# A change to a kernel

A Trainium2 kernel in raw Bass. Each change is traced through the code before it is run; then its result is given, and at the end why.

## The inputs

From the reference program:

~~~python
D_MODEL = 1024
BATCH = 1
SEQ = 1024
DEPTH = 2
N_MEM = 256
HEAD_DIM = 64
N_DIL_HEADS = 12
DIL_WIDTH = N_DIL_HEADS * HEAD_DIM
DIL_PATTERNS = ((128, 1), (512, 4), (2048, 16))
BLOCK = 128
N_SGU_GROUPS = 12
SGU_GROUP_DIM = 64
SGU_WIDTH = N_SGU_GROUPS * SGU_GROUP_DIM
CHUNK = 128
N_MEM_HEADS = 4
MEM_WIDTH = N_MEM_HEADS * HEAD_DIM
MIX_WIDTH = DIL_WIDTH + MEM_WIDTH
D_FF = ((-(-8 * D_MODEL // 3) + 255) // 256) * 256
DN_ALPHA = (2 * DEPTH) ** 0.25
DN_BETA = (8 * DEPTH) ** -0.25
N_A = (DEPTH + 1) // 2
N_B = DEPTH // 2
IN_A = 3 * DIL_WIDTH + MEM_WIDTH
IN_B = 2 * SGU_WIDTH + MEM_WIDTH
LN_EPS = 1e-5
kernel_name = "hybrid_dilated_gmlp_memory_deepnorm"
_drawn_inputs = setup_inputs
def setup_inputs(seed: int = 0) -> dict:
    key = jax.random.key(seed)
    ks = jax.random.split(key, 18)
    f32 = jnp.float32
    D = D_MODEL
    def nrm(k, shape, scale):
        return jax.random.normal(k, shape, f32) * scale
    return {
        "x": nrm(ks[0], (BATCH, SEQ, D), 1.0),
        "mem": nrm(ks[1], (BATCH, N_MEM, D), 1.0),
        "a_w_in": nrm(ks[2], (N_A, D, IN_A), D ** -0.5),
        "b_w_in": nrm(ks[3], (N_B, D, IN_B), D ** -0.5),
        "sgu_ln_g": 1.0 + nrm(ks[4], (N_B, SGU_WIDTH), 0.02),
        "sgu_ln_b": nrm(ks[5], (N_B, SGU_WIDTH), 0.02),
        "sgu_w_s": nrm(ks[6], (N_B, N_SGU_GROUPS, CHUNK, CHUNK), CHUNK ** -0.5),
        "sgu_b_s": 1.0 + nrm(ks[7], (N_B, N_SGU_GROUPS, CHUNK), 0.02),
        "w_mem_kv": nrm(ks[8], (DEPTH, D, 2 * MEM_WIDTH), D ** -0.5),
        "w_out": nrm(ks[9], (DEPTH, MIX_WIDTH, D), DN_BETA * MIX_WIDTH ** -0.5),
        "ln_mix_g": 1.0 + nrm(ks[10], (DEPTH, D), 0.02),
        "ln_mix_b": nrm(ks[11], (DEPTH, D), 0.02),
        "w_gate": nrm(ks[12], (DEPTH, D, D_FF), D ** -0.5),
        "w_up": nrm(ks[13], (DEPTH, D, D_FF), D ** -0.5),
        "w_down": nrm(ks[14], (DEPTH, D_FF, D), DN_BETA * D_FF ** -0.5),
        "ln_ffn_g": 1.0 + nrm(ks[15], (DEPTH, D), 0.02),
        "ln_ffn_b": nrm(ks[16], (DEPTH, D), 0.02),
    }
def setup_inputs(seed=0):
    import zlib
    import numpy as np
    out = dict(_drawn_inputs(seed))
    spreads = {}
    factors = {}
    for name, (base, spread) in spreads.items():
        noise = np.random.default_rng([zlib.crc32(name.encode()), seed]).standard_normal(out[name].shape)
        drawn = base * np.exp(spread * noise) if base else spread * noise
        out[name] = __import__('jax').numpy.asarray(drawn.astype(out[name].dtype))
    for name, factor in factors.items():
        out[name] = (out[name] * factor).astype(out[name].dtype)
    return out
~~~

## The kernel

This version passes the check below. Parts that the changes do not touch are left out, as marked.

~~~python
import numpy as np
import concourse.bass as bass
import concourse.mybir as mybir
F32 = mybir.dt.float32
F32R = mybir.dt.float32r
ALU = mybir.AluOpType
ACT = mybir.ActivationFunctionType
P = 128
S = 1024
D = 1024
M = 256
HD = 64
NT = S // P
KT = D // P
DIL_W = 768
MEM_W = 256
NDP = DIL_W // P
NMP = MEM_W // P
FF = 2816
NG = DIL_W // HD
NCH = FF // (2 * P)
ALPHA = float((2 * 2) ** 0.25)
EPS = 1e-5
PATTERNS = ((128, 1), (512, 4), (2048, 16))
UNIT = 1024
WS = 6
RS = 2
QSCALE = HD ** -0.5
U_MEM = (0, 98)
U_DIL = 6
U_V, U_U = 104, 110
U_OUT = (24, 116)
U_FFN = (32, 124)
U_END = 190
KB = 1024
A_XTH, A_XTL, A_XR = 0, 32 * KB, 64 * KB
A_WH, A_WL, A_RAW = 96 * KB, 120 * KB, 144 * KB
A_MV, A_MO, A_X = 152 * KB, 176 * KB, 184 * KB
A_SMALL = 206 * KB
def tables():
    d = (np.arange(P)[:, None] - np.arange(S)[None, :] + (S - P)).astype(np.int64)
    count = np.zeros(d.shape, np.int64)
    for window, dil in PATTERNS:
        count += (d >= 0) & (d <= window) & (d % dil == 0)
    slopes = np.exp2(-8.0 * (np.arange(NG) + 1.0) / NG).astype(np.float32)
    bias = np.where(count > 0, np.log(np.maximum(count, 1)) - slopes[:, None, None].astype(np.float64) * d, -1e30)
    return bias.astype(np.float32), np.eye(P, dtype=np.float32)
def build(nc, a, out):
    base = -(-nc.sbuf_base // 64) * 64
    def at(name, shape, dt, off):
        return nc.alloc_sbuf_tensor_at(name, shape, dt, offset=base + off)
    sems = {}
    def sem(name):
        if name not in sems:
            sems[name] = nc.alloc_semaphore(name)
        return sems[name]
    XTh = at("XTh", [P, KT, S], F32R, A_XTH)
    XTl = at("XTl", [P, KT, S], F32R, A_XTL)
    XR = at("XR", [P, NT, D], F32, A_XR)
    Wh = at("Wh", [P, WS, UNIT], F32R, A_WH)
    Wl = at("Wl", [P, WS, UNIT], F32R, A_WL)
    raw = at("raw", [P, RS, UNIT], F32, A_RAW)
    PTh = at("PTh", [P, 2, 4, 2, P], F32R, A_WH + 12 * KB)
    Kh = at("Kh", [P, S], F32R, A_WH + 20 * KB)
    PTl = at("PTl", [P, 2, 4, 2, P], F32R, A_WL + 12 * KB)
    Kl = at("Kl", [P, S], F32R, A_WL + 20 * KB)
    mixT = at("mixT", [P, NDP, S], F32, A_MV)
    MO = at("MO", [P, NMP, S], F32, A_MO)
    memTh = at("memTh", [P, KT, M], F32R, A_MV)
    memTl = at("memTl", [P, KT, M], F32R, A_MV + 8 * KB)
    memraw = at("memraw", [P, 2, D], F32, A_MV + 16 * KB)
    class MemBuf:
        Qh = at("mQh", [P, 2, S], F32R, A_X)
        Ql = at("mQl", [P, 2, S], F32R, A_X + 8 * KB)
        Vh = at("mVh", [P, 2, 192], F32R, A_MV + 16 * KB)
        Vl = at("mVl", [P, 2, 192], F32R, A_MV + 16 * KB + 1536)
        Pb = at("mP", [P, 3, M], F32, A_MV + 19 * KB)
        vT = at("mvT", [P, M], F32, A_MV + 22 * KB)
        RB = at("mRB", [P, 2, 2, HD], F32, A_WH + 21 * KB)
        RSb = at("mRS", [P, 2 * P], F32, A_X + 16 * KB)
        zero = at("mzero", [P, M], F32, A_WH + 22 * KB)
    class DilBuf:
        Qh = at("dQh", [P, 2, S], F32R, A_XR)
        Ql = at("dQl", [P, 2, S], F32R, A_XR + 8 * KB)
        Vh = at("dVh", [P, NT, 192], F32R, A_XR + 16 * KB)
        Vl = at("dVl", [P, NT, 192], F32R, A_XR + 22 * KB)
        RB = at("dRB", [P, 2, 2, HD], F32, A_XR + 28 * KB)
        RSb = at("dRS", [P, 2 * P], F32, A_XR + 29 * KB)
        Pb = at("dP", [P, 3, S], F32, A_X)
        B = at("dB", [P, 2, S], F32, A_X + 12 * KB)
        vT = at("dvT", [P, S], F32, A_X + 8 * KB)
    gb = at("gb", [P, 2, D], F32, A_X)
    g_mem = at("g_mem", [P, 1, D], F32, A_MO + 4 * KB)
    b_mem = at("b_mem", [P, 1, D], F32, A_X + 18 * KB)
    fbuf = at("fbuf", [P, 3, 512], F32, A_X + 8 * KB)
    hidh = at("hidh", [P, 2, S], F32R, A_MV)
    hidl = at("hidl", [P, 2, S], F32R, A_MV + 8 * KB)
    silu = at("silu", [P, 2, 512], F32, A_MO)
    hid = at("hid", [P, 2, 512], F32, A_MO + 4 * KB)
    V = at("V", [P, NT, DIL_W], F32, A_MV)
    WSh = at("WSh", [P, NG, P], F32R, A_X)
    WSl = at("WSl", [P, NG, P], F32R, A_X + 6 * KB)
    wsraw = at("wsraw", [P, NG, P], F32, A_X + 12 * KB)
    sgb = at("sgb", [P, 2, DIL_W], F32, A_X + 12 * KB)
    VSh = at("VSh", [P, 2, NT, HD], F32R, A_X + 12 * KB)
    VSl = at("VSl", [P, 2, NT, HD], F32R, A_X + 16 * KB)
    ub = at("ub", [P, 2, M], F32, A_X + 20 * KB)
    small_at = [A_SMALL]
    def small(name, shape):
        n = 4 * int(np.prod(shape[1:]))
        t = at(name, shape, F32, small_at[0])
        small_at[0] += -(-n // 32) * 32
        return t
    ident = small("ident", [P, P])
    mneg = small("mneg", [P, 16])
    den = small("den", [P, 16])
    rden = small("rden", [P, 16])
    st = small("st", [P, NT, 3, 6])
    mv = small("mv", [P, NT, 2])
    rstd = small("rstd", [P, NT])
    nmr = small("nmr", [P, NT])
    bst = small("bst", [P, NG])
    gcol = small("gcol", [P, 2, KT])
    eps = small("eps", [P, 1])
    zcol = small("zcol", [P, 1])
    tick = small("tick", [P, 16])
    ps = nc.alloc_psum_tensor("ps", [P, 8 * 512], F32)
    def bank(b, n=512, off=0):
        return ps[:, 512 * b + off:512 * b + off + n]
    def cols(w, c0):
        return w[:, bass.ds(c0, P)].rearrange("(k p) c -> p k c", p=P)
    def load(sp, u, src):
        if not (isinstance(u, int) and u < RS):
            sp.wait_ge(split_done, u - RS + 1)
        slot = load.turn % RS
        load.turn += 1
        dst = raw[:, slot, :]
        if len(src.shape) == 3:
            dst = dst.rearrange("p (k c) -> p k c", c=P)
        sp.dma_start(dst, src).then_inc(raw_landed[slot], 16)
    load.turn = 0
    split_done = sem("split_done")
    raw_landed = [sem(f"raw_landed{i}") for i in range(RS)]
    def used(u, c=None):
        for L in range(2):
            v = u - U_MEM[L]
            if 0 <= v < 3 * NMP:
                p = v // 3 + NMP * L
                return (sem("mem_v_proj"), p + 1) if v % 3 == 2 else (sem("mem_qk_proj"), 3 * p + (3, 2)[v % 3])
            v = u - U_OUT[L]
            if 0 <= v < KT:
                return go[L]("product", 16 * (v // 2 + 1))
            v = u - U_FFN[L]
            if 0 <= v < 6 * NCH:
# ... lines 155 to 165 left out
    def slot_of(u):
        if u < U_OUT[0]:
            return u % 3
        if u < U_MEM[1]:
            return u % WS
        return [2, 3, 4, 0, 1, 2][u - U_MEM[1]] if u < U_V else (u - U_V) % WS
    def user_before(u):
        return max((v for v in range(u) if slot_of(v) == slot_of(u)), default=None)
    def split(pool, u, before=None, turn=None, rounds=None, slot=None):
# ... lines 175 to 187 left out
    def three(dst, wh, wl, xh, xl, first, last):
        nc.tensor.matmul(dst, wh, xh, start=first, stop=False)
        nc.tensor.matmul(dst, wh, xl, start=False, stop=False)
        return nc.tensor.matmul(dst, wl, xh, start=False, stop=last)
    def wtile(slot, k):
        return Wh[:, slot, k * P:(k + 1) * P], Wl[:, slot, k * P:(k + 1) * P]
    def rows_in(dst, slot, xh, xl, lo, n):
        for k in range(KT):
            wh, wl = wtile(slot, k)
            mm = three(dst, wh, wl, xh[:, k, lo:lo + n], xl[:, k, lo:lo + n], k == 0, k == KT - 1)
        return mm
    def tile_of(n):
        return 2 * (n // 4) + n % 2, (n // 2) % 2
    def width(kind, n):
        return M if kind == "mem" else P * (tile_of(n)[0] + 1)
    def keytiles(kind, s):
        return 2 if kind == "mem" else 2 * (s // 2) + 2
    def items(kind):
        found = []
        for s in range(8):
            nk = keytiles(kind, s)
            for lo in range(0, nk, 4):
                found.append((s, lo, min(4, nk - lo), lo == 0, lo + 4 >= nk))
        return found
    def item_of(kind, s):
        return max(i for i, it in enumerate(items(kind)) if it[0] == s)
    def blocks(kind, it, i):
        s, lo, nk, _, last = it
        return nk - 1 if kind == "dil" and last and i == 0 else nk
    def pair_names(kind):
        def g(name, value=None):
            s = sem(f"{kind}_{name}")
            return s if value is None else (s, value)
        return g
    def qk_groups(kind):
        if kind == "mem":
            return [("q", 0, 0), ("k", 0, 2), ("q", 1, 1)]
        return [("q", 0, 0), ("q", 1, 1), ("k", 0, 2), ("k", 1, 3)]
    def s_banks(kind, n):
        if kind == "mem" or n < 8:
            return [n % 4], max(0, n - 3)
        return [2 * (n % 2), 2 * (n % 2) + 1], {8: 6, 9: 8}.get(n, n - 1)
    def s_view(kind, n):
        w, b = width(kind, n), s_banks(kind, n)[0][0]
        if w > 512:
            return ps[:, 512 * b:512 * b + 1024].rearrange("p (a c) -> p a c", c=512)[:, :, 0:w // 2]
        return bank(b, w)
    def qk_pe(pe, kind, j, u, slots):
        what, h, b = qk_groups(kind)[j]
        un = "qk".index(what)
        pe.wait_ge(split_done, u + un + 1)
        if what == "k" and kind == "mem":
            mm = rows_in(bank(b, M), slots[un], memTh, memTl, 0, M)
        else:
            mm = rows_in(bank(b), slots[un], XTh, XTl, h * 512, 512)
        mm.then_inc(sem(f"{kind}_qk_proj"), 1)
# ... lines 244 to 273 left out
    def pair_pe(pe, kind, pi, u, slots, fill):
# ... lines 275 to 279 left out
        NI = len(its)
# ... lines 281 to 293 left out
        def turn(i, ab):
            s, lo, nk, first, last = its[i]
            if first:
                pe.wait_ge(*g("probs", pi * 16 + 2 * s + ab + 1))
            if i >= 1:
                pe.wait_ge(*g("pt_low", pi * 2 * NI + 2 * (i - 1) + ab + 1))
            for k in range(blocks(kind, its[i], ab)):
                mm = nc.tensor.transpose(bank(4 + ab, P, k * P),
                                         bf.Pb[:, (2 * s + ab) % 3, (lo + k) * P:(lo + k + 1) * P], ident[:, :])
            mm.then_inc(g("turned"), 1)
        def pv(i):
# ... lines 305 to 307 left out
            if i == 0:
                pe.wait_ge(*g("v_low", (pi + 1) * nh))
            if kind == "dil" and last:
                pe.wait_ge(*g("pt_zero", (pi * 8 + s + 1) * 2))
            if hd == 0 and first and c >= 2:
# ... lines 313 to 325 left out
        def values(h):
            if h == 0:
                pe.wait_ge(split_done, u + 3)
            if kind == "mem":
                mm = rows_in(bank(4, M), slots[2], memTh, memTl, 0, M)
            else:
                mm = rows_in(bank(4 + h), slots[2], XTh, XTl, h * 512, 512)
            mm.then_inc(g("v_proj"), 1)
# ... lines 334 to 347 left out
        for i, (s, lo, nk, first, last) in enumerate(its):
# ... lines 349 to 366 left out
    def pair_act(act, kind, pi, fill):
# ... lines 368 to 372 left out
        NI = len(its)
        def v_copy(h):
            act.wait_ge(*g("v_proj", pi * nh + h + 1))
            n = min(512, Kn)
            nc.scalar.activation(bf.vT[:, h * 512:h * 512 + n], bank(4 + h, n), ACT.Copy).then_inc(g("v_copied"), 1)
        def v_high(j):
            act.wait_ge(*g("v_turned", pi * nh + j + 1))
            m = min(4, Kn // P)
            src = bank(6 + j, m * P).rearrange("p (t a d) -> p t a d", a=2, d=HD)
            for hd in range(2):
                nc.scalar.activation(bf.Vh[:, 4 * j:4 * j + m, 2 * HD * hd:2 * HD * hd + HD],
                                     src[:, :, hd, :], ACT.Copy).then_inc(g("v_high"), 1)
        def exp(n):
            act.wait_ge(*g("logits", pi * 16 + n + 1))
            p = bf.Pb[:, n % 3, 0:width(kind, n)]
            nc.scalar.activation(p, p, ACT.Exp, bias=mneg[:, n:n + 1], scale=-1.0,
                                 accum_out=den[:, n:n + 1]).then_inc(g("probs"), 1)
        def pt_high(i, ab):
            act.wait_ge(*g("turned", pi * 2 * NI + 2 * i + ab + 1))
            if i >= 2:
                act.wait_ge(*g("pv", pi * NI + i - 1))
            k = blocks(kind, its[i], ab)
            if k:
                nc.scalar.activation(PTh[:, i % 2, 0:k, ab, :], bank(4 + ab, k * P).rearrange("p (k q) -> p k q", q=P),
                                     ACT.Copy).then_inc(g("pt_high"), 1)
        def rden_copy(c):
            act.wait_ge(*g("rden_turned", pi * 4 + c + 1))
            nc.scalar.activation(bf.RSb[:, :], bank(6 + c % 2, 256, 256), ACT.Copy).then_inc(g("rden_copied"), 1)
        v_copy(0)
        exp(0)
        if nh == 2:
            v_copy(1)
        exp(1)
        for j in range(nh):
            v_high(j)
        for i, (s, lo, nk, first, last) in enumerate(its):
            pt_high(i, 0)
            if first and last and s < 7:
                exp(2 * s + 2)
            if last and not first and s < 7:
                exp(2 * s + 3)
            pt_high(i, 1)
            if first and not last and s < 7:
                exp(2 * s + 2)
            if first and last and s < 7:
                exp(2 * s + 3)
            if last and s % 2 == 0 and s >= 2:
                rden_copy(s // 2 - 1)
        if fill:
            fill[0]()
        rden_copy(3)
        for f in fill[1:]:
            f()
    def pair_dve(dve, kind, pi, dst, fill, beside=lambda i: None):
        g = pair_names(kind)
        bf = MemBuf if kind == "mem" else DilBuf
        nh = 1 if kind == "mem" else 2
        its = items(kind)
        NI = len(its)
        def v_low(j):
            dve.wait_ge(*g("v_high", (pi * nh + j + 1) * 2))
            m = 2 if kind == "mem" else 4
            src = bank(6 + j, m * P).rearrange("p (t a d) -> p t a d", a=2, d=HD)
            for hd in range(2):
                vs = (slice(None), slice(4 * j, 4 * j + m), slice(2 * HD * hd, 2 * HD * hd + HD))
                ins = nc.vector.tensor_tensor(bf.Vl[vs], src[:, :, hd, :], bf.Vh[vs].bitcast(F32), ALU.subtract)
            ins.then_inc(g("v_low"), 1)
        def logits(n):
            qt, hd = tile_of(n)
            w = width(kind, n)
            dve.wait_ge(*g("scores", pi * 16 + n + 1))
            if n == 2:
                dve.wait_ge(*g("v_turned", (pi + 1) * nh))
            if n >= 3:
                dve.wait_ge(*g("turned", pi * 2 * NI + 2 * item_of(kind, (n - 3) // 2) + (n - 3) % 2 + 1))
            if kind == "dil":
                if n == 0 or n == 2:
                    dve.wait_ge(*g(f"bias_landed{hd}", (pi + 1) * 16))
                bias = bf.B[:, hd, S - P - qt * P:S - P - qt * P + w]
            else:
                bias = bf.zero[:, :]
            nc.vector.memset(tick[:, n:n + 1], 0.0)
            o = bf.Pb[:, n % 3, 0:w]
            if w > 512:
                bias = bias.rearrange("p (a c) -> p a c", a=2)
                o = o.rearrange("p (a c) -> p a c", a=2)
            nc.vector.tensor_tensor_reduce(o, s_view(kind, n), bias, -1.0, 3e38, ALU.add, ALU.min,
                                           mneg[:, n:n + 1]).then_inc(g("logits"), 1)
        def pt_low(i, ab):
            dve.wait_ge(*g("pt_high", pi * 2 * NI + 2 * i + ab + 1))
            k = blocks(kind, its[i], ab)
            nc.vector.tensor_tensor(PTl[:, i % 2, 0:k, ab, :], bank(4 + ab, k * P).rearrange("p (k q) -> p k q", q=P),
                                    PTh[:, i % 2, 0:k, ab, :].bitcast(F32), ALU.subtract).then_inc(g("pt_low"), 1)
        def zero(i):
            if i >= 2:
                dve.wait_ge(*g("pv", pi * NI + i - 1))
            k = its[i][2] - 1
            nc.vector.memset(PTh[:, i % 2, k, 0, :].bitcast(F32), 0.0).then_inc(g("pt_zero"), 1)
            nc.vector.memset(PTl[:, i % 2, k, 0, :].bitcast(F32), 0.0).then_inc(g("pt_zero"), 1)
        def rden_of(c):
            t0 = 4 * c
            dve.wait_ge(*g("probs", pi * 16 + t0 + 4))
            if c >= 1:
                dve.wait_ge(*g("rden_turned", pi * 4 + c))
            nc.vector.reciprocal(rden[:, t0:t0 + 4], den[:, t0:t0 + 4]).then_inc(g("rden"), 1)
            dve.wait_ge(*g("rden", pi * 4 + c + 1))
            src = rden[:, t0:t0 + 4].rearrange("p (h i) -> p i h", h=2).unsqueeze(3).to_broadcast([P, 2, 2, HD])
            nc.vector.tensor_copy(bf.RB[:, :, :, :], src).then_inc(g("rden_wide"), 1)
        def mix(c):
            dve.wait_ge(*g("rden_copied", pi * 4 + c + 1))
            nc.vector.tensor_tensor(dst(pi, c), bank(6 + c % 2, 256), bf.RSb[:, :], ALU.mult).then_inc(g("mixed"), 1)
        logits(0)
        logits(1)
        for j in range(nh):
            v_low(j)
        for i, (s, lo, nk, first, last) in enumerate(its):
            if first and s < 7:
                logits(2 * s + 2)
            if last and not first and s < 7:
                logits(2 * s + 3)
            pt_low(i, 0)
            if first and last and s < 7:
                logits(2 * s + 3)
            if last and kind == "dil":
                zero(i)
            pt_low(i, 1)
            if last and s % 2 == 0 and s >= 2:
                mix(s // 2 - 1)
            if last and s % 2 == 1:
                rden_of(s // 2)
            beside(i)
        if fill:
            fill[0]()
        mix(3)
        for f in fill[1:]:
            f()
    def fills(make, kind):
        return [lambda j=j: make(j) for j in range(len(qk_groups(kind)))]
    def mem_dst(pi, c):
        return MO[:, pi % NMP, c * 256:(c + 1) * 256]
    def dil_dst(pi, c):
        return mixT[:, bass.ds(pi, 1), c * 256:(c + 1) * 256].rearrange("p a c -> p (a c)")
    def turn_pe(pe, g, t, src, nk=KT, bb=0):
        if t >= 2:
            pe.wait_ge(*g("xt_low", t - 1))
        b = bb + 2 * (t % 2)
        for k in range(nk):
            mm = nc.tensor.transpose(bank(b + k // 4, P, (k % 4) * P), src[:, k * P:(k + 1) * P], ident[:, :])
        mm.then_inc(g("xt_turned"), 1)
    def turned(t, nk, bb):
        b = bb + 2 * (t % 2)
        return ps[:, 512 * b:512 * b + nk * P].rearrange("p (k q) -> p k q", q=P)
    def turn_act(act, g, t, nk=KT, bb=0, high=XTh):
        act.wait_ge(*g("xt_turned", t + 1))
        nc.scalar.activation(high[:, 0:nk, t * P:(t + 1) * P], turned(t, nk, bb), ACT.Copy).then_inc(g("xt_high"), 1)
    def turn_dve(dve, g, t, nk=KT, bb=0, high=XTh, low=XTl):
        dve.wait_ge(*g("xt_high", t + 1))
        nc.vector.tensor_tensor(low[:, 0:nk, t * P:(t + 1) * P], turned(t, nk, bb),
                                high[:, 0:nk, t * P:(t + 1) * P].bitcast(F32), ALU.subtract).then_inc(g("xt_low"), 1)
    def acc_pe(pe, g, c, u, lhs, slots, ready, after=None, tiles=range(NT)):
        pe.wait_ge(split_done, u + 2)
        for t in tiles:
            ready(t)
            for h in range(2):
                n = 2 * t + h
                if not (isinstance(c, int) and c * 16 + n < 4):
                    pe.wait_ge(*g("added", c * 16 + n - 3 + g.credit))
                for k in range(2):
                    lh, ll = lhs(k, t)
                    mm = three(bank(4 + n % 4), lh, ll, Wh[:, slots[k], h * 512:(h + 1) * 512],
                               Wl[:, slots[k], h * 512:(h + 1) * 512], k == 0, k == 1)
                mm.then_inc(g("product"), 1)
            if after:
                after(t)
    def acc_dve(dve, g, c, t, scaled=None):
        for h in range(2):
            n = 2 * t + h
            dve.wait_ge(*g("product", c * 16 + n + 1))
            x = XR[:, t, h * 512:(h + 1) * 512]
            if scaled:
                nc.vector.scalar_tensor_tensor(x, x, scaled, bank(4 + n % 4), ALU.mult, ALU.add).then_inc(g("added"), 1)
            else:
                nc.vector.tensor_tensor(x, x, bank(4 + n % 4), ALU.add).then_inc(g("added"), 1)
    def row_bank(g, j):
        if j < KT and g is gf[0]:
            return 4 + j % 4, (j - 4 if j >= 4 else None)
        if j < KT:
            return (j, None) if j < 4 else (2 + j % 2, j - 2)
        return 4 + (j + 2) % 4, (j - 4 if j >= KT + 4 else None)
    def row_turn(pe, g, j, c):
        h, k = j // KT, j % KT
        if k == 0:
            pe.wait_ge(*g("normed", 4 * h + 4))
        if j == KT or (j == 0 and g is gf[0]):
            pe.wait_ge(*g("added", c * 16 + 8 * (h + 1 if g is gf[0] else 2) + g.credit))
        b, before = row_bank(g, j)
        if before is not None:
            pe.wait_ge(*g("affine", before + 1))
        for i in range(4):
            mm = nc.tensor.transpose(bank(b, P, i * P), XR[:, 4 * h + i, k * P:(k + 1) * P], ident[:, :])
        mm.then_inc(g("row_turned"), 1)
    def norm_pe_after(pe, g, c):
        def after(t):
            for j in {6: range(4), 7: (4, 5)}.get(t, ()):
                row_turn(pe, g, j, c)
        return after
    def xt_unit(x, j):
        return x[:, j % KT, 512 * (j // KT):512 * (j // KT) + 512]
    def row_act(act, g, j):
        act.wait_ge(*g("row_turned", j + 1))
        if j == 0:
            act.wait_ge(*g("col_landed", 32))
        if j >= 3:
            act.wait_ge(*g("xt_low", j - 2))
        k = j % KT
        nc.scalar.activation(fbuf[:, j % 3, :], bank(row_bank(g, j)[0]), ACT.Identity, bias=gcol[:, 1, k:k + 1],
                             scale=gcol[:, 0, k:k + 1]).then_inc(g("affine"), 1)
    def row_pool(pool, g, units):
        for j in units:
            pool.wait_ge(*g("affine", j + 1))
            nc.gpsimd.tensor_tensor(xt_unit(XTh, j), fbuf[:, j % 3, :], zcol[:, 0:1].to_broadcast([P, 512]),
                                    ALU.add).then_inc(g("xt_high"), 1)
    def row_dve(dve, g, j):
        dve.wait_ge(*g("xt_high", j + 1))
        nc.vector.tensor_tensor(xt_unit(XTl, j), fbuf[:, j % 3, :], xt_unit(XTh, j).bitcast(F32),
                                ALU.subtract).then_inc(g("xt_low"), 1)
    DVE_GAIN, DVE_SHIFT = (7,), (1, 3, 5, 6, 7)
    def shifted(g, t):
        if g is gf[1] and t in DVE_SHIFT:
            return sem("final_dve"), DVE_SHIFT.index(t) + 1
        n = t if g is not gf[1] else sum(q not in DVE_SHIFT for q in range(t))
        return g("shifted", n + 1)
    UNITS_AT = {5: (0, 1, 2, 3), 6: (4, 5, 6, 7)}
    def norm_dve(dve, g, c, tiles, units=()):
        nself = 3 * tiles[0]
        for t in list(tiles) + [tiles[-1] + 1]:
            if t in tiles:
                acc_dve(dve, g, c, t)
                dve.wait_ge(*g("added", c * 16 + 2 * t + 2 + g.credit))
                for h in range(2):
                    nc.vector.bn_stats(st[:, t, h, :], XR[:, t, h * 512:(h + 1) * 512]).then_inc(g("ln_self"), 1)
                nself += 2
                dve.wait_ge(*g("ln_self", nself))
                nc.vector.bn_aggr(mv[:, t, :], st[:, t, 0:2, :].rearrange("p a b -> p (a b)")).then_inc(g("stats"), 1)
            if t > tiles[0]:
                q = t - 1
                dve.wait_ge(*g("root", t))
                nc.vector.reciprocal(rstd[:, q:q + 1], rstd[:, q:q + 1]).then_inc(g("ln_self"), 1)
                nself += 1
                dve.wait_ge(*g("ln_self", nself))
                nc.vector.tensor_scalar(nmr[:, q:q + 1], mv[:, q, 0:1], rstd[:, q:q + 1], -1.0, ALU.mult,
                                        ALU.mult).then_inc(g("rstd"), 1)
            if t in units:
                for j in units[t]:
                    row_dve(dve, g, j)
    def final_dve(dve, q):
        g = gf[1]
        if q in DVE_GAIN:
            dve.wait_ge(*g("normed", q + 1))
            nc.vector.tensor_tensor(XR[:, q, :], XR[:, q, :], gb[:, 0, :], ALU.mult).then_inc(sem("final_gain"), 1)
            dve.wait_ge(sem("final_gain"), DVE_GAIN.index(q) + 1)
        elif q in DVE_SHIFT:
            dve.wait_ge(*g("gained", q + 1))
        if q in DVE_SHIFT:
            nc.vector.tensor_tensor(XR[:, q, :], XR[:, q, :], gb[:, 1, :], ALU.add).then_inc(sem("final_dve"), 1)
    def norm_act(act, g, tiles, units=()):
        for t in list(tiles) + [tiles[-1] + 1]:
            if t in tiles:
                act.wait_ge(*g("stats", t + 1))
                nc.scalar.activation(rstd[:, t:t + 1], mv[:, t, 1:2], ACT.Sqrt, bias=eps[:, 0:1]).then_inc(g("root"), 1)
            if t > tiles[0]:
                q = t - 1
                act.wait_ge(*g("rstd", t))
                nc.scalar.activation(XR[:, q, :], XR[:, q, :], ACT.Identity, bias=nmr[:, q:q + 1],
                                     scale=rstd[:, q:q + 1]).then_inc(g("normed"), 1)
            if t in units:
                for j in units[t]:
                    row_act(act, g, j)
    def norm_pool(pool, g, tiles, done=0, last=False):
        pool.wait_ge(*g("gb_landed", 32))
        gain, shift = (g_mem[:, 0, :], b_mem[:, 0, :]) if g is gf[0] else (gb[:, 0, :], gb[:, 1, :])
        for n, t in enumerate(tiles, done):
            if last:
                pool.wait_ge(*g("normed", t + 1))
                if t in DVE_GAIN:
                    continue
            else:
                pool.wait_ge(*g("row_turned", KT * (t // 4 + 1)))
            nc.gpsimd.tensor_tensor(XR[:, t, :], XR[:, t, :], gain, ALU.mult).then_inc(g("gained"), 1)
            if last and t in DVE_SHIFT:
                continue
            pool.wait_ge(*g("gained", n + 1))
            nc.gpsimd.tensor_tensor(XR[:, t, :], XR[:, t, :], shift, ALU.add).then_inc(g("shifted"), 1)
    def odd_rows_dve(dve, g, t):
        dve.wait_ge(*g("gb_landed", 32))
        dve.wait_ge(*g("row_turned", KT * (t // 4 + 1)))
        nc.vector.tensor_tensor(XR[:, t, :], XR[:, t, :], gb[:, 0, :], ALU.mult).then_inc(g("odd_gained"), 1)
        dve.wait_ge(*g("odd_gained", t // 2 + 1))
        nc.vector.tensor_tensor(XR[:, t, :], XR[:, t, :], gb[:, 1, :], ALU.add).then_inc(g("odd_shifted"), 1)
    def load_cols(eng, g, gain, shift):
        with nc.allow_non_contiguous_dma(reason="1024 gains and shifts, once"):
            for i, w in enumerate((gain, shift)):
                eng.dma_start(gcol[:, i, :], w.rearrange("(k p) -> p k", p=P)).then_inc(g("col_landed"), 16)
    def load_row(eng, g, w, dst):
        n = w.shape[0]
        eng.dma_start(dst, w.rearrange("(a n) -> a n", a=1).to_broadcast([P, n])).then_inc(g("gb_landed"), 16)
    def load_gb(eng, g, gain, shift, dst):
        load_row(eng, g, gain, dst[:, 0, :])
        load_row(eng, g, shift, dst[:, 1, :])
    class Names:
        def __init__(self, phase, rises=(), layer=0, credit=0):
            self.phase, self.rises, self.layer, self.credit = phase, dict(rises), layer, credit
        def __call__(self, name, value=None):
            s = sem(f"{self.phase}_{name}")
            return s if value is None else (s, value + self.layer * self.rises.get(name, 0))
    NORM = {"row_turned": 2 * KT, "affine": 2 * KT, "xt_high": 2 * KT, "xt_low": 2 * KT, "stats": NT, "root": NT,
            "rstd": NT, "normed": NT, "gained": NT, "shifted": NT, "ln_self": 3 * NT, "gb_landed": 32,
            "col_landed": 32}
    OUT = {**NORM, **{x: NT // 2 for x in ("gained", "shifted", "odd_gained", "odd_shifted")}, "product": 16 * KT // 2, "added": 16 * KT // 2}
    FFN = {**NORM, "product": 16 * NCH, "added": 16 * NCH,
           **{x: 4 * NCH for x in ("gate", "up", "silu", "gated", "hid_high", "hid_low")}}
    gi = Names("in")
    gm = [Names("memory", {"xt_turned": 2, "xt_high": 2, "xt_low": 2}, L) for L in range(2)]
    go = [Names("out", OUT, L) for L in range(2)]
    gf = [Names("ffn", FFN, L, 4) for L in range(2)]
    def ffn_slots(L):
        return [slot_of(U_FFN[L] + j) for j in range(6)]
    def ffn_pe(pe, L, c, first, last):
        g = gf[L]
        sl = ffn_slots(L)
        u = U_FFN[L] + c * 6
        start = 0
        def ready(t):
            if t % 4 == 0:
                pe.wait_ge(*g("hid_low", c * 4 + 2 * (t // 4) + 2 + 2))
        def products(tiles):
            acc_pe(pe, g, c, u + 4, lambda k, t: (hidh[:, k, t * P:(t + 1) * P], hidl[:, k, t * P:(t + 1) * P]),
                   sl[4:6], ready, tiles=tiles)
        if first:
            pe.wait_ge(split_done, u + 2)
            for k in range(KT):
                if k in (3, 4):
                    row_turn(pe, go[L], 3 + k, None)
                pe.wait_ge(*go[L]("xt_low", k + 1))
                for j, name in enumerate(("gate", "up")):
                    mm = three(bank(j), *wtile(sl[j], k), XTh[:, k, 0:512], XTl[:, k, 0:512], k == 0, k == KT - 1)
                    if k == KT - 1:
                        mm.then_inc(g(name), 1)
            start = 1
        for i in range(start, 4):
            h, m = i // 2, i % 2
            if first and i == 2:
                pe.wait_ge(*go[L]("xt_low", 2 * KT))
            if h == 0:
                pe.wait_ge(split_done, u + 2 * m + 2)
            pe.wait_ge(*g("gated", c * 4 + i - 2 + 1 + 2))
            for j, name in enumerate(("gate", "up")):
                for k in range(KT):
                    if first and i == 1 and k == (5, 2)[j]:
                        for q in range(4):
                            row_turn(pe, go[L], KT + 4 * j + q, KT // 2 - 1)
                    if last and L == 0 and (i, j, k) in ((3, 0, 0), (3, 0, 5)):
                        for q in range(4):
                            row_turn(pe, g, 4 * (k > 0) + q, c)
                    mm = three(bank(2 * (i % 2) + j), *wtile(sl[2 * m + j], k), XTh[:, k, h * 512:h * 512 + 512],
                               XTl[:, k, h * 512:h * 512 + 512], k == 0, k == KT - 1)
                mm.then_inc(g(name), 1)
                if last and (i, j) == (2, 0):
                    products(range(4))
        if last and L == 0:
            pe.wait_ge(*g("affine", KT))
        products(range(4, NT) if last else range(NT))
    def ffn_silu(act, L, c, i):
        g = gf[L]
        act.wait_ge(*g("gate", c * 4 + i + 1))
        act.wait_ge(*g("gated", c * 4 + i - 2 + 1 + 2))
        nc.scalar.activation(silu[:, i % 2, :], bank(2 * (i % 2)), ACT.Silu).then_inc(g("silu"), 1)
    def ffn_high(act, L, c, i):
        g = gf[L]
        h, m = i // 2, i % 2
        act.wait_ge(*g("gated", c * 4 + i + 1 + 2))
        nc.scalar.activation(hidh[:, m, h * 512:(h + 1) * 512], hid[:, i % 2, :], ACT.Copy).then_inc(g("hid_high"), 1)
    def ffn_gated(dve, L, c, i):
        g = gf[L]
        dve.wait_ge(*g("silu", c * 4 + i + 1))
        dve.wait_ge(*g("up", c * 4 + i + 1))
        dve.wait_ge(*g("hid_low", c * 4 + i - 2 + 1 + 2))
        nc.vector.tensor_tensor(hid[:, i % 2, :], silu[:, i % 2, :], bank(2 * (i % 2) + 1),
                                ALU.mult).then_inc(g("gated"), 1)
    def ffn_low(dve, L, c, i):
        g = gf[L]
        h, m = i // 2, i % 2
        dve.wait_ge(*g("hid_high", c * 4 + i + 1))
        nc.vector.tensor_tensor(hidl[:, m, h * 512:(h + 1) * 512], hid[:, i % 2, :],
                                hidh[:, m, h * 512:(h + 1) * 512].bitcast(F32),
                                ALU.subtract).then_inc(g("hid_low"), 1)
    def ffn_first(row, one, two, rest=lambda i: None):
        for j in range(KT, 2 * KT):
            row(j)
        for i in range(4):
            one(i)
            two(i)
            rest(i)
    gvp, gup, gsg = Names("vproj"), Names("uproj"), Names("sgu")
    def wide_pe(pe, g, u, n):
        j, t = n // NT, n % NT
        if t == 0:
            pe.wait_ge(split_done, u + 2 * j + 2)
        if n >= 4:
            pe.wait_ge(*g("gelu", n - 3))
        elif g is gup:
            pe.wait_ge(*gvp("gelu", 3 * NT - 3 + n))
        s0 = slot_of(u + 2 * j)
        dst = bank(n % 4, M).rearrange("p (a c) -> p a c", c=P)
        for k in range(KT):
            mm = three(dst, XTh[:, k, t * P:(t + 1) * P], XTl[:, k, t * P:(t + 1) * P],
                       Wh[:, s0:s0 + 2, k * P:(k + 1) * P], Wl[:, s0:s0 + 2, k * P:(k + 1) * P],
                       k == 0, k == KT - 1)
        mm.then_inc(g("product"), 1)
    def channels(n):
        return V[:, n % NT, (n // NT) * M:(n // NT + 1) * M]
    MIX_AT = {3: (0, 1, 2, 3), 4: (4, 5), 5: (6, 7), 6: (8, 9), 7: (10, 11)}
    def turn_ws(pe):
        pe.wait_ge(*gsg("lower", 1))
        for i in range(NG):
            mm = nc.tensor.transpose(bank(4 + i // 4, P, (i % 4) * P), wsraw[:, i, :], ident[:, :])
        mm.then_inc(gsg("ws_turned"), 1)
    def sgu_pe(pe):
        for n in range(3 * NT):
            wide_pe(pe, gvp, U_V, n)
            if n == 8:
                turn_ws(pe)
        for n in range(3 * NT):
            wide_pe(pe, gup, U_U, n)
            if n in MIX_AT:
                pe.wait_ge(*gsg("ws_low", 1))
            for i in MIX_AT.get(n, ()):
                pe.wait_ge(*gsg("v_low", i + 1))
                if i >= 4:
                    pe.wait_ge(*gsg("gate", i - 3))
                three(bank(4 + i % 4), WSh[:, i, :], WSl[:, i, :],
                      VSh[:, i % 2, :, :].rearrange("p a b -> p (a b)"),
                      VSl[:, i % 2, :, :].rearrange("p a b -> p (a b)"), True, True).then_inc(gsg("spatial"), 1)
            t = n - 2 * NT - 1
            if t >= 0:
                sgu_turn(pe, t)
        sgu_turn(pe, NT - 1)
    def sgu_turn(pe, t):
        pe.wait_ge(*gsg("gate", NG))
        pe.wait_ge(*gup("gated", 2 * NT + t + 1))
        turn_pe(pe, gup, t, V[:, t, :], DIL_W // P, 4)
    def sgu_act(act):
        act.wait_ge(sem("mem_mixed"), 8 * NMP + 1)
        act.dma_start(wsraw[:, :, :], a["sgu_w_s"][0].rearrange("g t s -> t g s")).then_inc(gsg("ws_landed"), 16)
        with nc.allow_non_contiguous_dma(reason="1536 biases, once"):
            act.dma_start(bst[:, :], a["sgu_b_s"][0].rearrange("g t -> t g")).then_inc(gsg("bs_landed"), 16)
        for n in range(3 * NT):
# ... lines 830 to 841 left out
        def gelu(n):
            act.wait_ge(*gup("product", n + 1))
            if n >= 2:
                act.wait_ge(*gup("gated", n - 1))
            nc.scalar.activation(ub[:, n % 2, :], bank(n % 4, M), ACT.Gelu_apprx_tanh).then_inc(gup("gelu"), 1)
# ... lines 847 to 857 left out
        act.wait_ge(*gsg("spatial", NG))
        load_gb(act, go[1], a["ln_mix_g"][1], a["ln_mix_b"][1], gb)
        def turn(t):
            ts = slice(t * P, (t + 1) * P)
            turn_act(act, gup, t, DIL_W // P, 4)
            nc.scalar.activation(XTh[:, 6:8, ts], MO[:, :, ts], ACT.Copy).then_inc(gup("mo_high"), 1)
# ... lines 864 to 893 left out
        def gate(i):
            dve.wait_ge(*gsg("spatial", i + 1))
            nc.vector.tensor_scalar(V[:, :, i * HD:(i + 1) * HD], bank(4 + i % 4).rearrange("p (t c) -> p t c", c=HD),
                                    bst[:, i:i + 1], None, ALU.add).then_inc(gsg("gate"), 1)
        def gated(n):
            dve.wait_ge(*gup("gelu", n + 1))
            dve.wait_ge(*gsg("gate", 4 * (n // NT) + 4))
            nc.vector.tensor_tensor(channels(n), channels(n), ub[:, n % 2, :], ALU.mult).then_inc(gup("gated"), 1)
# ... lines 902 to 912 left out
        def turn(t):
            ts = slice(t * P, (t + 1) * P)
            turn_dve(dve, gup, t, DIL_W // P, 4)
            dve.wait_ge(*gup("mo_high", t + 1))
            nc.vector.tensor_tensor(XTl[:, 6:8, ts], MO[:, :, ts], XTh[:, 6:8, ts].bitcast(F32),
                                    ALU.subtract).then_inc(gup("mo_low"), 1)
# ... lines 919 to 924 left out
    def sgu_start(pool):
        pool.wait_ge(*gsg("ws_landed", 16))
        nc.gpsimd.affine_select(out=wsraw[:, :, :], in_=wsraw[:, :, :], compare_op=ALU.is_ge, fill=0.0, base=0,
                                pattern=[[0, NG], [-1, P]], channel_multiplier=1).then_inc(gsg("lower"), 1)
    def sgu_pool(pool):
        for t in range(NT):
            pool.wait_ge(*gsg("gained", t + 1))
            nc.gpsimd.tensor_tensor(V[:, t, :], V[:, t, :], sgb[:, 1, :], ALU.add).then_inc(gsg("shifted"), 1)
    DILSL = [0, 1, 2]
    X_FROM = [0, 1, 2, 4, 6, 8]
    X_PARTS = len(X_FROM) - 1
    MIX_ORDER = [0, 1, 2, 3, 4, 6, 7, 5]
# ... lines 937 to 942 left out
        def mem_units(L):
            for p in range(NMP):
                u = U_MEM[L] + 3 * p
                load(sp, u, cols(w[L], mem_q[L] + p * P))
                load(sp, u + 1, cols(a["w_mem_kv"][L], p * P))
                load(sp, u + 2, cols(a["w_mem_kv"][L], MEM_W + p * P))
        def out_units(L):
            for k in range(KT):
                if L == 0 and k == 4:
                    for i in range(4):
                        if i == 0:
                            sp.wait_ge(sem("dil_scores"), 16 * NDP)
                        if i == 2:
                            sp.wait_ge(sem("dil_mixed"), 4 * NDP + 1)
                        sp.dma_start(XR[:, 2 * i:2 * i + 2, :],
                                     a["x"][0, 256 * i:256 * i + 256, :].rearrange("(t p) d -> p t d", p=P)
                                     ).then_inc(sem(f"x_again{i}"), 16)
                load(sp, U_OUT[L] + k, a["w_out"][L][k * P:(k + 1) * P, :])
        def ffn_units(L):
            with sp.Fori(0, NCH) as c:
                u = U_FFN[L] + c * 6
                for m in range(2):
                    load(sp, u + 2 * m, cols(a["w_gate"][L], c * 256 + m * P))
                    load(sp, u + 2 * m + 1, cols(a["w_up"][L], c * 256 + m * P))
                for k in range(2):
                    load(sp, u + 4 + k, a["w_down"][L][bass.ds(c * 256 + k * P, P), :])
# ... lines 969 to 994 left out
    def _(pool):
        nc.gpsimd.memset(zcol[:, :], 0.0).then_inc(sem("zcol_set"), 1)
        pool.wait_ge(sem("zcol_set"), 1)
        def mix_pool(pool, i):
            if i == 0:
                pool.wait_ge(sem("dil_v_proj"), 2 * NDP)
                pool.wait_ge(sem("dil_mixed"), 4 * (NDP - 1) + 1)
            j = MIX_ORDER[i]
            src = mixT[:, j, :] if j < NDP else MO[:, j - NDP, :]
            nc.gpsimd.tensor_tensor(XTh[:, j, :], src, zcol[:, 0:1].to_broadcast([P, S]), ALU.add
                                    ).then_inc(sem("mix_high"), 1)
            pool.wait_ge(sem("mix_high"), i + 1)
            nc.gpsimd.tensor_tensor(XTl[:, j, :], src, XTh[:, j, :].bitcast(F32), ALU.subtract
                                    ).then_inc(sem("mix_low"), 1)
# ... lines 1009 to 1014 left out
        def ffn_units(L):
            for j in range(4):
                split(pool, U_FFN[L] + j)
            row_pool(pool, go[L], range(2 * KT))
            for j in range(4, 6):
                split(pool, U_FFN[L] + j)
            norm_pool(pool, go[L], range(0, NT, 2))
            with pool.Fori(1, NCH) as c:
                for j in range(6):
                    split(pool, U_FFN[L] + c * 6 + j, used(U_FFN[L] + j, c - 1), (U_FFN[L] + j) % RS,
                          U_FFN[L] // 2 + c * 3 + j // 2 + 1, slot_of(U_FFN[L] + j))
# ... lines 1026 to 1047 left out
    def _(pe):
# ... lines 1049 to 1066 left out
        for L in range(2):
            def slots(p):
                return [slot_of(U_MEM[L] + 3 * p + j) for j in range(3)]
            def mem_qk(p):
                return fills(lambda j: qk_pe(pe, "mem", j, U_MEM[L] + 3 * p, slots(p)), "mem")
            def dil_qk(p):
                return fills(lambda j: qk_pe(pe, "dil", j, U_DIL + p * 3, DILSL), "dil")
            if L == 0:
                pe.wait_ge(*gi("xt_low", NT))
# ... lines 1076 to 1078 left out
            else:
# ... lines 1080 to 1086 left out
                for j in range(KT, 2 * KT):
                    if j == KT + 2:
                        pe.wait_ge(*gm[1]("xt_low", 2))
                    row_turn(pe, gf[0], j, NCH - 1)
                k_()
                pe.wait_ge(*gf[0]("xt_low", 2 * KT))
# ... lines 1093 to 1096 left out
            if L == 0:
                with pe.Fori(0, NDP - 1) as p:
                    pair_pe(pe, "dil", p, p * 3 + U_DIL, DILSL, dil_qk(p + 1))
                pair_pe(pe, "dil", NDP - 1, U_DIL + 3 * (NDP - 1), DILSL, [])
                pe.wait_ge(sem("dil_mixed"), 4 * NDP + 1)
            else:
# ... lines 1103 to 1105 left out
            for c in range(KT // 2):
                def ready(t):
                    if L == 0 and t == 0:
                        if c == 2:
                            pe.wait_ge(sem("last_low"), 1)
                        pe.wait_ge(sem("mix_low"), min(2 * c + 2, KT - 1) if c != 2 else 5)
                    if L == 1 and c == 0:
                        pe.wait_ge(*gup("mo_low", t + 1))
                u = U_OUT[L] + 2 * c
                acc_pe(pe, go[L], c, u,
                       lambda k, t: (XTh[:, 2 * c + k, t * P:(t + 1) * P], XTl[:, 2 * c + k, t * P:(t + 1) * P]),
                       [slot_of(u), slot_of(u + 1)], ready, after=norm_pe_after(pe, go[L], c) if c == 3 else None)
            ffn_pe(pe, L, 0, True, False)
            with pe.Fori(1, NCH - 1) as c:
# ... lines 1120 to 1122 left out
    def _(act):
# ... lines 1124 to 1134 left out
        for L in range(2):
            def mem_qk(p):
                return fills(lambda j: qk_act(act, "mem", NMP * L + p, j), "mem")
            def dil_qk(p):
                return fills(lambda j: qk_act(act, "dil", p, j), "dil")
            if L == 0:
                for f in mem_qk(0):
# ... lines 1142 to 1144 left out
            if L == 0:
                with act.Fori(0, NDP - 1) as p:
                    pair_act(act, "dil", p, dil_qk(p + 1))
                pair_act(act, "dil", NDP - 1, [])
                act.wait_ge(sem("dil_mixed"), 4 * NDP + 1)
                nc.scalar.activation(XTh[:, NDP - 1, :], mixT[:, NDP - 1, :], ACT.Copy).then_inc(sem("last_high"), 1)
                load_gb(act, go[0], a["ln_mix_g"][0], a["ln_mix_b"][0], gb)
            else:
                sgu_act(act)
            load_cols(act, go[L], a["ln_mix_g"][L], a["ln_mix_b"][L])
            norm_act(act, go[L], range(NT), UNITS_AT)
            ffn_first(lambda j: row_act(act, go[L], j), lambda i: ffn_silu(act, L, 0, i), lambda i: ffn_high(act, L, 0, i))
            load_cols(act, gf[L], a["ln_ffn_g"][L], a["ln_ffn_b"][L]) if L == 0 else None
            act.wait_ge(*go[L]("shifted", NT // 2))
            act.wait_ge(*go[L]("odd_shifted", NT // 2))
            if L == 0:
                act.wait_ge(sem("mix_low"), KT - 1)
# ... lines 1162 to 1191 left out
    def _(dve):
        def clear_queries(g, bf):
            for q in (bf.Qh, bf.Ql):
                nc.vector.memset(q[HD:P, 0, :].bitcast(F32), 0.0).then_inc(g("cleared"), 1)
                nc.vector.memset(q[0:HD, 1, :].bitcast(F32), 0.0).then_inc(g("cleared"), 1)
        def attention_start(g, bf, times=1, queries=True):
            if queries:
                clear_queries(g, bf)
            for v in (bf.Vh, bf.Vl):
                nc.vector.memset(v[:, :, HD:2 * HD].bitcast(F32), 0.0).then_inc(g("cleared"), 1)
            dve.wait_ge(*g("cleared", 6 * times))
            if times == 1:
                dve.sem_inc(g("mixed"), 1)
# ... lines 1205 to 1208 left out
        def memory_start(L):
            g = pair_names("mem")
            nc.vector.memset(MemBuf.zero[:, :], 0.0).then_inc(g("zeroed"), 1)
            dve.wait_ge(*g("zeroed", L + 1))
            attention_start(g, MemBuf, L + 1, queries=L == 1)
# ... lines 1214 to 1217 left out
        for L in range(2):
            def mem_qk(p):
                return fills(lambda j: qk_dve(dve, "mem", NMP * L + p, j), "mem")
            def dil_qk(p):
                return fills(lambda j: qk_dve(dve, "dil", p, j), "dil")
            if L == 0:
                for f in mem_qk(0):
                    f()
            for p in range(NMP):
                def beside(i):
                    if L == 1 and p == 1 and i == 1:
                        dve.wait_ge(*gf[0]("shifted", NT))
                fill = mem_qk(p + 1) if p < NMP - 1 else dil_qk(0) if L == 0 else []
                if L == 0 and p == 0:
                    fill[0] = lambda f=fill[0]: (clear_queries(pair_names("dil"), DilBuf), f())
                    fill[2] = lambda f=fill[2]: (attention_start(pair_names("dil"), DilBuf, queries=False), f())
                pair_dve(dve, "mem", NMP * L + p, mem_dst, fill, beside)
            if L == 0:
                with dve.Fori(0, NDP - 1) as p:
                    pair_dve(dve, "dil", p, dil_dst, dil_qk(p + 1))
                pair_dve(dve, "dil", NDP - 1, dil_dst, [])
                dve.wait_ge(sem("last_high"), 1)
                nc.vector.tensor_tensor(XTl[:, NDP - 1, :], mixT[:, NDP - 1, :], XTh[:, NDP - 1, :].bitcast(F32),
# ... lines 1241 to 1243 left out
            for c in range(KT // 2 - 1):
                for t in range(NT):
                    if L == 0 and c == 0 and t % 2 == 0:
                        dve.wait_ge(sem(f"x_again{t // 2}"), 16)
                    acc_dve(dve, go[L], c, t, ALPHA if c == 0 else None)
            if L == 0:
                dve.sem_inc(gf[L]("gated"), 2)
                dve.sem_inc(gf[L]("hid_low"), 2)
                dve.sem_inc(gf[L]("added"), 4)
            norm_dve(dve, go[L], KT // 2 - 1, range(NT), UNITS_AT)
            ffn_first(lambda j: row_dve(dve, go[L], j), lambda i: ffn_gated(dve, L, 0, i),
                      lambda i: ffn_low(dve, L, 0, i), lambda i: odd_rows_dve(dve, go[L], 2 * i + 1))
            for t in range(NT):
                dve.wait_ge(*go[L]("odd_shifted" if t % 2 else "shifted", t // 2 + 1))
                acc_dve(dve, gf[L], 0, t, ALPHA)
            with dve.Fori(1, NCH - 1) as c:
# ... lines 1260 to 1291 left out
_INS = ["x", "mem", "a_w_in", "b_w_in", "sgu_ln_g", "sgu_ln_b", "sgu_w_s", "sgu_b_s", "w_mem_kv", "w_out",
        "ln_mix_g", "ln_mix_b", "w_gate", "w_up", "w_down", "ln_ffn_g", "ln_ffn_b"]
def kernel(**inputs):
    import concourse.bacc as bacc
    from concourse.bass_utils import run_bass_kernel_spmd
    nc = bacc.Bacc("TRN2", target_bir_lowering=False, num_devices=1)
    arrays = {n: np.ascontiguousarray(inputs[n]) for n in _INS}
    arrays.update(zip(("c_bias", "c_ident"), tables()))
    a = {n: nc.dram_tensor(f"in_{n}", v.shape, mybir.dt.from_np(v.dtype), kind="ExternalInput").ap()
         for n, v in arrays.items()}
    out = nc.dram_tensor("out_0", (1, S, D), F32, kind="ExternalOutput").ap()
    build(nc, a, out)
    r = run_bass_kernel_spmd(nc, [{f"in_{n}": v for n, v in arrays.items()}], core_ids=[0])
    return r.results[0]["out_0"]
~~~

## The check

Each version is built for the chip and then run in the instruction-level simulator with its race detector on. The run must end, and the outputs must be finite and agree with the reference within bounds. A version can fail by a data race, a semaphore race, a deadlock, NaN or inf, wrong values, a read of memory that it has not written, or a refusal by the build. The simulator fills memory that was never written with NaN and refuses most reads of bytes that still belong to an earlier tile.

## Change 1, to the kernel above

~~~diff
--- before.py
+++ after.py
@@ -31,7 +31,6 @@
 U_V, U_U = 104, 110
 U_OUT = (24, 116)
 U_FFN = (32, 124)
-U_END = 190
 KB = 1024
 A_XTH, A_XTL, A_XR = 0, 32 * KB, 64 * KB
 A_WH, A_WL, A_RAW = 96 * KB, 120 * KB, 144 * KB
@@ -490,11 +489,11 @@
                 logits(2 * s + 2)
             if last and not first and s < 7:
                 logits(2 * s + 3)
+            if last and kind == "dil":
+                zero(i)
             pt_low(i, 0)
             if first and last and s < 7:
                 logits(2 * s + 3)
-            if last and kind == "dil":
-                zero(i)
             pt_low(i, 1)
             if last and s % 2 == 0 and s >= 2:
                 mix(s // 2 - 1)
@@ -573,8 +572,9 @@
         mm.then_inc(g("row_turned"), 1)
     def norm_pe_after(pe, g, c):
         def after(t):
-            for j in {6: range(4), 7: (4, 5)}.get(t, ()):
-                row_turn(pe, g, j, c)
+            if t == 6:
+                for j in range(4):
+                    row_turn(pe, g, j, c)
         return after
     def xt_unit(x, j):
         return x[:, j % KT, 512 * (j // KT):512 * (j // KT) + 512]
@@ -710,8 +710,9 @@
                    sl[4:6], ready, tiles=tiles)
         if first:
             pe.wait_ge(split_done, u + 2)
+            pe.wait_ge(*go[L]("affine", 2))
             for k in range(KT):
-                if k in (3, 4):
+                if 1 <= k <= 4:
                     row_turn(pe, go[L], 3 + k, None)
                 pe.wait_ge(*go[L]("xt_low", k + 1))
                 for j, name in enumerate(("gate", "up")):
~~~

### Trace

1. The hunks in order:
   - `U_END = 190` is removed.
   - In `pair_dve`, `zero(i)` moves ahead of `pt_low(i, 0)`; it touches PTh, PTl, `pv`, `pt_zero`.
   - `norm_pe_after` keeps row units 0..3 at t=6 and drops units 4 and 5 at t=7.
   - `ffn_pe` with `first` gains a wait on `affine` 2 and turns rows at k=1..4 instead of 3, 4; it touches banks 0..3, `row_turned`, `affine`, `xt_low`.

2. Does anything read `U_END`? No printed line does. Units are computed from `U_FFN`, `U_OUT`, `U_MEM`, `U_DIL`, `U_V`, `U_U`. Parts of `used` and `split` are left out, so only the printed text is settled.

3. Does `zero` overlap the copies now pending? Dil items have widths 2, 2, 4, 4, then (4, 2) twice and (4, 4) twice, so NI=12. At i=0, nk=2 and `blocks` for ab=0 is 1: `pt_high(0,0)` and `pt_low(0,0)` write block 0, while `zero` writes block k=1, ab=0. At i=5, (4,4,2) gives the same. At i=11, nk=4: copies write 0..2 and zero writes 3. The ab=1 copies use another index. All are disjoint, and no item has k=0.

4. Can the earlier `pv` wait form a cycle? At i=5, `zero` waits for `pv` at pi*12+4, which is `pv(3)`. `pt_low(5,0)` waits for `pt_high(5,0)`, which itself waits for exactly `pv` pi*12+i-1. Thus `pv(3)` already had to precede the next DVE instruction, and no DVE work stood between them except the moved `zero`. At i=11 the value is pi*12+10 on both. No cycle can be new.

5. At i=0 and 1, `zero` has no `pv` wait. Could it overwrite PTh still read by the preceding pair? It formerly followed `pt_high`, which follows the new pair's `turned`. Now DVE has first executed the preceding pair's `mix(3)`, which reads the `pv` result for s=6,7 from bank 7 after `rden_copied`, then `logits(0)`..`logits(2)`, each waiting for new `scores` from PE. The Trainium skill on TensorE says matmuls complete in program order, so a later PE increment covers earlier reads. Exact PE placement is partly left out, but `mix(3)` needs those results. The first dil pair follows a mem pair ending with the same `mix(3)`. `pt_zero` still rises by 2 per s, 16 per pair, matching `(pi * 8 + s + 1) * 2`.

6. Are row units still turned once and in order? Units 0..3 run after tile 6; then 3+k for k=1,2,3,4 gives 4,5,6,7. Units 8..15 come at i=1. The total is 16, matching `2 * KT`.

7. Bank reuse. `row_bank` puts units 0..3 in banks 0..3, then 4,5,6,7 in 2,3,2,3 behind `affine` 3,4,5,6. The k=0 gate and up matmuls write banks 0 and 1, last read by `row_act` 0 and 1. The old `row_turn(4)` wait for `affine` 3 covered that; is it lost? The added `affine` 2 wait covers precisely units 0 and 1. For L=1 `Names` adds 16, giving 18, with ACT the sole producer. Banks 2 and 3, rewritten at i=1, are covered by `xt_low` 8 at k=7. The open gate/up groups occupy banks 0 and 1, so a transpose in bank 2 or 3 cannot clear their bits.

8. Can the later turning of 4 and 5 lock up?
   - `split_done` u+2: POOL performs four splits before `row_pool`. Their slots 2..5 were last used by out units with v=2..5, needing `product` at most 48, already issued.
   - k=0: `xt_low` 1 comes from ACT, POOL and DVE unit 0 at t=5, whose turn came after tile 6. PE tile 6 waits for `added` only through tile 4, and tile 7 through tile 5.
   - k=1: `affine` 3 needs unit 2, already turned; `xt_low` 2 follows.
   - k=2: `affine` 4 needs `xt_low` 1 in `row_act(3)`, available.
   - k=3: `affine` 5 is `row_act(4)`, needing `row_turned` 5 (issued k=1), `xt_low` 2 and `stats` 7 from tile 6.
   - k=4: `affine` 6 needs `row_turned` 6 from k=2 and `xt_low` 3. Unit 4's `xt_low` 5 then follows.
   - k=5..7: units 5..7 are turned by k=2..4.
   DVE sits at t=6 on units 4..7 before `acc_dve(7)`, yet none of these needs tile 7's addition.

9. Are the data sources intact? Units 4..7 read XR tiles 0..3, normalised by `normed` 4. Gain and shift wait for `row_turned` 8, so the delayed reads stay ahead of them. XTh columns 6 and 7 are rewritten only after c=3 products.

10. No fault was found. The riskiest access is the k=0 matmul into banks 0 and 1, closed by `pe.wait_ge(*go[L]("affine", 2))`; next is `zero(0)`, closed by the preceding `mix(3)`. The forecast is that the version passes, with a small remainder for unprinted lines.

Verdict before the run: it passes the check (chance of passing: 92 in 100).

### Result

The version passed the check.

## Why change 1 passed

A near version failed with a data race:

~~~text
PsumBankConflict: PSUM bank conflict (core 0): PE WRITE(ps) and the earlier Activation READ(ps) both use PSUM bank 1, partitions 0-31, and nothing orders them: the earlier instruction is Activation instruction #459 and engine PE is only synchronized with Activation instructions through #458.
Prior Instruction I-8753 : ACT Activation wait:S[out_row_turned]>=2 out=[dt.float32@fbuf_85_set+512:[[1536, 128], [1, 512]]] in=[dt.float32@ps_set+512:[[4096, 128], [1, 512]], dt.float32@gcol_107_set+9:[[16, 128], [1, 1]], dt.float32@gcol_107_set+1:[[16, 128], [1, 1]], 0] func=ActivationFunctionType.Identity  update:S[out_affine]++1
[cut]
~~~

From that version to this one:

~~~diff
--- before.py
+++ after.py
@@ -711,4 +711,5 @@
         if first:
             pe.wait_ge(split_done, u + 2)
+            pe.wait_ge(*go[L]("affine", 2))
             for k in range(KT):
                 if 1 <= k <= 4:
~~~

The easiest place to break was the start of the FFN's first matmuls. Row units 0 to 3 are transposed into banks 0 to 3, and ACT reads each bank in `row_act`. The first `three(bank(j), ...)` calls then write banks 0 and 1. In the passing kernel `row_turn` of unit 4 ran at t=7 and waited for `affine` 3, so both reads were finished. The change moves unit 4 to k=1, after the k=0 matmuls.

The near version lacked `pe.wait_ge(*go[L]("affine", 2))`. Beside `split_done`, its k=0 matmuls waited only for `xt_low` 1, which covers unit 0. The message shows ACT instruction #459 (I-8753), waiting for `out_row_turned` 2, reading bank 1, with PE ordered only through #458. That is unit 1; the PE write is likely the k=0 "up" matmul, which the message does not name. With `affine` 2, ACT has finished units 0 and 1.

The rule, from the message and the Trainium skill's PSUM page, is that two engines may not use one bank and quadrant unordered.

The moved `zero(i)` writes block nk-1 of ab=0, which the ab=0 copies omit through `blocks`, and its `pv` wait equals the one in `pt_high`.

On a chip. No chip run of this version is shown, and a pass in the simulator leaves that open.

The trace in hindsight. The forecast was right. Step 7 decided it: it found the lost `affine` 3 cover and named `affine` 2 as covering banks 0 and 1, which the near version's message bears out. Recounted: units 4 to 7 wait for `affine` 3 to 6, 16 units are turned, NI is 12, and `product` is at most 48. Step 5 rests partly on the left-out PE placement in `pair_pe`, and step 2 on printed text only. The pass settles, for the simulator, the doubt about `zero(0)` against the preceding pair, the absence of a new deadlock, and the removal of `U_END`.

To carry over. When a transpose that carries a semaphore wait is moved later on PE, list the bank readers that its wait had also covered, and check that every matmul now issued before it waits for those of its own banks.
